# A change to a kernel

A Trainium2 kernel in raw Bass. Each change is traced through the code before it is run; then its result is given, and at the end why.

## The inputs

From the reference program:

~~~python
D_MODEL = 1024
BATCH = 1
SEQ = 512
DEPTH = 2
N_A_LAYERS = DEPTH // 2
N_B_LAYERS = DEPTH - N_A_LAYERS
PLE_DIM = 256
NORM_EPS = 1e-6
DN_HEADS = 8
DN_DK = 128
DN_DV = 128
DN_CONV = 4
DN_CHUNK = 64
DN_QK = DN_HEADS * DN_DK
DN_V = DN_HEADS * DN_DV
DN_IN = 2 * DN_QK + 2 * DN_V + 2 * DN_HEADS
DIL_CONFIGS = ((128, 1), (512, 4), (2048, 16))
N_ATT_GROUPS = len(DIL_CONFIGS)
HEAD_DIM = 128
Q_PER_GROUP = 4
KV_PER_GROUP = 2
Q_REP = Q_PER_GROUP // KV_PER_GROUP
ATT_BLOCK = 128
ALIBI_MAX = 8.0
Q_WIDTH = N_ATT_GROUPS * Q_PER_GROUP * HEAD_DIM
KV_WIDTH = N_ATT_GROUPS * 2 * KV_PER_GROUP * HEAD_DIM
ATT_OUT = Q_PER_GROUP * HEAD_DIM
MOE_GROUPS = 4
MOE_EXPERTS_PER_GROUP = 8
MOE_EXPERTS = MOE_GROUPS * MOE_EXPERTS_PER_GROUP
MOE_TOPK = 2
MOE_HIDDEN = 512
MOE_BLOCK = 128
kernel_name = 'yoco_deltanet_dilated_hmoe'
~~~

The reference program's inputs, by name, type and shape:

~~~text
x: float32 [1, 512, 1024]
p: float32 [2, 1, 512, 256]
a_norm: float32 [1, 1024]
a_w_in: float32 [1, 1024, 4112]
a_conv: float32 [1, 4, 3072]
a_A_log: float32 [1, 8]
a_dt_bias: float32 [1, 8]
a_o_norm: float32 [1, 128]
a_w_out: float32 [1, 1024, 1024]
kv_norm: float32 [1024]
w_kv: float32 [1024, 1536]
k_norm: float32 [3, 128]
b_norm: float32 [1, 1024]
b_w_q: float32 [1, 1024, 1536]
b_q_norm: float32 [1, 3, 128]
b_w_out: float32 [1, 512, 1024]
ffn_norm: float32 [2, 1024]
w_router_group: float32 [2, 1024, 4]
b_router_group: float32 [2, 4]
w_router_expert: float32 [2, 1024, 32]
b_router_expert: float32 [2, 32]
w1: float32 [2, 32, 1024, 512]
w3: float32 [2, 32, 1024, 512]
w2: float32 [2, 32, 512, 1024]
ple_norm: float32 [2, 1024]
w_ple_gate: float32 [2, 1024, 1024]
w_ple_proj: float32 [2, 256, 1024]
~~~

## The kernel

This version passes the check below. Parts that the changes do not touch are left out, as marked.

~~~python
from contextlib import ExitStack
import concourse.bass as bass
from concourse import mybir
import numpy as np
F32 = mybir.dt.float32
BF16 = mybir.dt.bfloat16
I32 = mybir.dt.int32
ACT = mybir.ActivationFunctionType
ALU = mybir.AluOpType
AX = mybir.AxisListType
P = 128
D = 1024
SEQ = 512
NT = SEQ // P
DC = D // P
HALF = 512
EPS = 1e-6
PLE = 256
HEADS, DK = 8, 128
# ... lines 20 to 22 left out
DILS, WINDOW = (1, 4, 16), 128
MG, ME = 4, 8
EXPERTS = MG * ME
PAIRS = EXPERTS // 2
FF = 512
FC = FF // P
SLOTS = 64
BIG = 1e30
NOT_CHOSEN = 65536.0
RING = 6
def wait(eng, sem, value):
    if isinstance(value, int) and value <= 0:
        return
    eng.wait_ge(sem, value)
class Chain:
    def __init__(self, eng, sem, start=0):
        self.eng, self.sem, self.n, self.start = eng, sem, 0, start
    def link(self, ins):
        self.n += 1
        ins.then_inc(self.sem, 1)
        self.eng.wait_ge(self.sem, self.start + self.n)
class Ring:
# ... lines 45 to 53 left out
    def taken(self, slot, sem, value):
        self.takes[slot] += 1
        self.free[slot] = (sem, value)
# ... lines 57 to 59 left out
    pass
def bcast(ap, axis, n):
    shape = list(ap.shape)
    shape.insert(axis, n)
    return ap.unsqueeze(axis).to_broadcast(shape)
# ... lines 65 to 70 stand in the diff
    if slot < RING:
        return k.ring[:, slot, :]
    return k.ring2[:, slot - RING, :] if slot < RING + 2 else k.ring3[:, slot - RING - 2, :]
def pieces_in_slot(slot):
    return (PAIRS * PIECES - 1 - slot) // SLOTS_IN_RING + 1
def load_expert_pair(k, layer, pair, load):
    for m, (w, chunks) in enumerate(((k.w1, DC), (k.w3, DC), (k.w2, FC))):
        src = w[layer].rearrange("(q e) (p c) n -> q p e (c n)", e=2, c=chunks)
# ... lines 79 to 83 left out
def prefetch_experts(sp, k, layer, slots=range(RING)):
# ... lines 85 to 88 left out
def gate(k, layer, half):
# ... lines 90 to 94 left out
def norm_semaphores(k, tag):
    s = Net()
    (s.ss, s.ss_odd, s.var, s.std, s.rstd, s.xn, s.xn_odd, s.turned, s.xnT, s.xnT_odd) = (
        k.sem(f"{tag}_{name}") for name in
        ("ss", "ss_odd", "var", "std", "rstd", "xn", "xn_odd", "turned", "xnT", "xnT_odd"))
    return s
def norm_chunk(pe, s, c):
    pe.wait_ge(s.xnT_odd if c % 2 else s.xnT, c // 2 + 1)
def norm_scalar(act, k, s, gain, fresh=True, meanwhile=None, banks=DC):
    if fresh:
        norm_scalar_rows(act, k, s)
    if meanwhile:
        meanwhile()
    for c in range(1, DC, 2):
        act.wait_ge(s.turned, c + 1)
        act.activation(k.xnT[:, c, :], k.bank[c % banks][:, :], ACT.Copy, scale=gain[:, c:c + 1]).then_inc(s.xnT_odd, 1)
def norm_scalar_rows(act, k, s, arrived=None, tiles=range(0, NT, 2)):
    for t in tiles:
        if arrived:
            act.wait_ge(*arrived[t])
        act.activation(k.xn[:, t, :], k.H[:, t, :], ACT.Square, accum_out=k.ss[:, t:t + 1]).then_inc(s.ss, 1)
    act.wait_ge(s.var, 1)
    act.activation(k.std[:, :], k.var[:, :], ACT.Sqrt).then_inc(s.std, 1)
    act.wait_ge(s.rstd, 1)
    for t in range(1, NT, 2):
        act.activation(k.xn[:, t, :], k.H[:, t, :], ACT.Copy, scale=k.rstd[:, t:t + 1]).then_inc(s.xn_odd, 1)
def load_sqrt_table(act, k):
    act.activation(k.scrap[:, :], k.eps, ACT.Sqrt)
def norm_vector(dve, k, s, gain, fresh=True, banks=DC):
    if fresh:
        norm_vector_rows(dve, k, s)
    for c in range(0, DC, 2):
        dve.wait_ge(s.turned, c + 1)
        dve.tensor_scalar(k.xnT[:, c, :], k.bank[c % banks][:, :], gain[:, c:c + 1], None,
                          ALU.mult).then_inc(s.xnT, 1)
def norm_vector_rows(dve, k, s, arrived=None, tiles=range(1, NT, 2)):
    for t in tiles:
        if arrived:
            dve.wait_ge(*arrived[t])
        dve.tensor_tensor_reduce(k.xn[:, t, :], k.H[:, t, :], k.H[:, t, :], 1.0, 0.0, ALU.mult, ALU.add,
                                 accum_out=k.ss[:, t:t + 1]).then_inc(s.ss_odd, 1)
    dve.wait_ge(s.ss_odd, len(tiles))
    dve.wait_ge(s.ss, NT - len(tiles))
    dve.tensor_scalar(k.var[:, :], k.ss[:, :], 1.0 / D, EPS, ALU.mult, ALU.add).then_inc(s.var, 1)
    dve.wait_ge(s.std, 1)
    dve.reciprocal(k.rstd[:, :], k.std[:, :]).then_inc(s.rstd, 1)
# ... lines 141 to 146 stand in the diff
            pe.wait_ge(s.xn_odd if t % 2 else s.xn, t // 2 + 1)
        for c in chunks:
            if t == 0 and c >= banks:
                norm_chunk(pe, s, c - banks)
            last = pe.transpose(k.bank[c % banks][:, t * P:(t + 1) * P], k.xn[:, t, c::DC], k.ident)
            if t == NT - 1:
                last.then_inc(s.turned, 1)
def gate_semaphores(k):
    g = norm_semaphores(k, "dg")
    g.x = [(k.sem(f"dg_x{t}"), 16) for t in range(NT)]
    (g.early, g.late, g.cb, g.ab, g.eb, g.shifted, g.es, g.ln, g.eA, g.glog, g.sums, g.eG, g.diff, g.steps,
     g.acts) = (
        k.sem(f"dg_{name}") for name in
        ("early", "late", "cb", "ab", "eb", "shifted", "es", "ln", "eA", "glog", "sums", "eG", "diff", "steps",
         "acts"))
    return g
def gates_tensor(pe, k, g):
    pe.wait_ge(g.early, k.n_early)
    norm_tensor(pe, k, g)
    norm_chunk(pe, g, DC - 2)
    norm_chunk(pe, g, DC - 1)
    for t in range(NT):
        for c in range(DC):
            last = pe.matmul(k.bank[2][:, t * 2 * HEADS:(t + 1) * 2 * HEADS], k.xnT[:, c, t * P:(t + 1) * P],
                             k.w_ab[:, c, :], start=(c == 0), stop=(c == DC - 1))
    last.then_inc(g.ab, 1)
def gates_sums(pe, k, g):
# ... lines 174 to 176 left out
    pe.matmul(k.bank[3][:, NT * HEADS:2 * NT * HEADS], k.ones, glog, start=True, stop=True).then_inc(g.sums, 1)
def gates_scalar(act, k, g):
    norm_scalar_rows(act, k, g, g.x)
    act.wait_ge(g.early, k.n_early)
    norm_scalar(act, k, g, k.g_a, fresh=False)
    act.activation(k.consts_b[:, 0, :], k.ones, ACT.Copy).then_inc(g.cb, 1)
    act.activation(k.consts_b[:, 1, :], k.before, ACT.Copy).then_inc(g.cb, 1)
# ... lines 184 to 186 left out
    act.activation(k.beta[:, :, :], ab[:, :, 0:HEADS], ACT.Exp, scale=-1.0).then_inc(g.eb, 1)
    act.activation(k.sp[:, :, :], k.sp[:, :, :], ACT.Exp, scale=-1.0).then_inc(g.es, 1)
    act.wait_ge(g.es, 1)
    act.activation(k.sp[:, :, :], k.sp[:, :, :], ACT.Ln, bias=1.0).then_inc(g.ln, 1)
    act.wait_ge(g.sums, 1)
# ... lines 192 to 197 left out
def gates_vector(dve, k, g):
    norm_vector_rows(dve, k, g, g.x)
    dve.wait_ge(g.early, k.n_early)
    norm_vector(dve, k, g, k.g_a, fresh=False)
# ... lines 202 to 229 left out
FIRST_LEVEL = BLOCK.bit_length() - 1
# ... lines 231 to 236 left out
def delta_semaphores(k):
    s = Net()
    (s.proj_qk, s.proj_vz, s.conv, s.conv_v, s.cstep, s.sil, s.sil_v, s.sil_z, s.sq, s.ssq, s.grow, s.gB,
     s.clip, s.ln, s.rn, s.qkn, s.grams, s.turned, s.dec, s.eg, s.kt, s.L, s.A, s.qg, s.vstep, s.zeroed,
     s.exported, s.blocks, s.init, s.inv, s.flipped, s.returned, s.C, s.tok, s.v_turned, s.X, s.Xs, s.Y, s.Vs,
     s.Z, s.Ts, s.W, s.nW, s.u, s.us, s.dS, s.St, s.o, s.osq, s.oss, s.ln_o, s.rn_o, s.og_step, s.og) = (
         k.sem(f"dn_{name}") for name in
# ... lines 244 to 248 left out
    s.qk_landed = [k.sem(f"dn_qk_landed{i}") for i in range(2)]
    s.vz_landed = [k.sem(f"dn_vz_landed{i}") for i in range(2)]
    s.inverse = [k.sem(f"dn_inverse{i}") for i in range(2)]
    return s
def invert_blocks(pool, k, s, g):
    part = slice(64 * g, 64 * (g + 1))
    L = k.Lb[part, :].rearrange("p (i j) -> p i j", i=BLOCK)
    T = k.Tb[part, :].rearrange("p (i j) -> p i j", i=BLOCK)
# ... lines 257 to 271 left out
def delta(k, loads, following):
    g = gate_semaphores(k)
    done, added = k.sem("dn_done"), k.sem("dn_added")
    s = delta_semaphores(k)
    R = k.R
    bank = k.bank
# ... lines 278 to 283 left out
    with nc_block(k) as block:
        @block.tensor
        def _(pe):
# ... lines 287 to 332 left out
            def keys(h, rest):
# ... lines 334 to 356 left out
                last.then_inc(s.turned, 1)
# ... lines 358 to 361 left out
            def recur(h, rest):
                T, V = k.T[:, h % 2, :, :], k.V[:, h % 2, :, :]
# ... lines 364 to 398 left out
                for t in range(NT):
                    last = pe.matmul(tile(bank[3], t), V[:, t, :], k.vb[:, t, :], start=True, stop=(t == 0),
                                     skip_group_check=True)
# ... lines 402 to 415 left out
                    last = pe.matmul(tile(bank[7], t), k.us[:, t, :], k.A[:, h, t, :], start=(t == 0), stop=True,
                                     skip_group_check=True)
# ... lines 418 to 449 left out
        def _(dve):
# ... lines 451 to 522 left out
            def recur(h):
                T, V = k.T[:, h % 2, :, :], k.V[:, h % 2, :, :]
                for l in range(JOINS):
# ... lines 526 to 531 left out
                    else:
                        dve.wait_ge(s.Z, h + 1)
                        even = blocks(T, FIRST_LEVEL, 0)
                        dve.tensor_copy(even, blocks(bank[5], FIRST_LEVEL, 0)).then_inc(s.Ts, 1)
# ... lines 536 to 538 left out
                    odd = blocks(V, FIRST_LEVEL + l, 1)
                    dve.tensor_tensor(odd, odd, blocks(bank[4], FIRST_LEVEL + l, 1), ALU.subtract).then_inc(s.Vs, 1)
                if h:
                    outputs(h - 1)
                for t in range(NT - 1):
# ... lines 544 to 547 left out
                    else:
                        dve.wait_ge(s.St, 3 * h + t)
                        dve.scalar_tensor_tensor(new, old, head_of(k.eGlast, h)[:, t:t + 1], tile(bank[4], t),
                                                 ALU.mult, ALU.add).then_inc(s.St, 1)
# ... lines 552 to 567 left out
            for u in range(2 * NT):
                dve.wait_ge(done, u + 1)
                out = k.H[:, u % NT, u // NT * HALF:(u // NT + 1) * HALF]
                dve.tensor_tensor(out, out, bank[OUT_BANKS[u]][:, :], ALU.add).then_inc(added, 1)
        @block.scalar
        def _(act):
            def silu_qk(h):
                if h >= 2:
                    act.wait_ge(s.qg, h - 1)
                    act.wait_ge(s.turned, h - 1)
# ... lines 578 to 580 left out
                for j in range(2):
                    act.wait_ge(s.sil, 2 * h + j + 1)
                    act.activation(k.sqr[:, j, :], k.qk[:, h % 2, j, :], ACT.Square).then_inc(s.sq, 1)
# ... lines 584 to 591 left out
            def keys(h):
# ... lines 593 to 595 left out
                for j in range(2):
                    act.wait_ge(s.ln, 2 * h + j + 1)
                    act.activation(k.rnorm[:, j, :], k.rnorm[:, j, :], ACT.Exp, scale=-0.5).then_inc(s.rn, 1)
                act.wait_ge(s.clip, 2 * h + 1)
                act.activation(k.L[:, h, :, :], k.L[:, h, :, :], ACT.Exp, scale=-1.0).then_inc(s.dec, 1)
# ... lines 601 to 608 left out
                act.wait_ge(s.turned, h + 1)
                act.activation(k.kt[:, h, :, :], four(bank[6][:, :]), ACT.Copy).then_inc(s.kt, 1)
            def root(h):
                act.wait_ge(s.oss, h + 1)
                act.activation(k.rnorm[:, 2, :], bank[2][:, :], ACT.Ln, bias=k.eps[:, 0:1],
                               scale=1.0 / DK).then_inc(s.ln_o, 1)
                act.wait_ge(s.ln_o, h + 1)
                act.activation(k.rnorm[:, 2, :], k.rnorm[:, 2, :], ACT.Exp, scale=-0.5).then_inc(s.rn_o, 1)
            def recur(h):
# ... lines 618 to 620 left out
                act.activation(k.nWT[:, :], bank[6][:, :], ACT.Copy, scale=-1.0).then_inc(s.nW, 1)
                for t in range(NT):
                    act.wait_ge(s.u, 4 * h + t + 1)
                    act.activation(k.us[:, t, :], tile(bank[3], t), ACT.Copy).then_inc(s.us, 1)
                act.wait_ge(s.o, h + 1)
                act.activation(k.osq[:, :], bank[7][:, :], ACT.Square).then_inc(s.osq, 1)
# ... lines 627 to 637 left out
        def _(pool):
# ... lines 639 to 644 left out
        def _(sp):
# ... lines 646 to 711 left out
def feature_semaphores(k, tag):
    s = norm_semaphores(k, tag)
    (s.proj, s.sq, s.sums, s.ln, s.rn, s.out, s.scaled, s.vproj, s.v) = (
        k.sem(f"{tag}_{name}") for name in
        ("proj", "sq", "sums", "ln", "rn", "out", "scaled", "vproj", "v"))
    return s
def attend_semaphores(k):
    s = Net()
    (s.S, s.biased, s.peak, s.exp, s.inv, s.prob, s.turned, s.PTa, s.PTb, s.O, s.out, s.dist, s.w_out, s.done,
     s.added) = (
        k.sem(f"at_{name}") for name in
# ... lines 723 to 725 left out
def square(act, k, s, n, bank):
    act.wait_ge(s.proj, n + 1)
    if n >= 2:
        act.wait_ge(s.sums, n - 1)
    act.activation(k.sqr[:, n % 2, :], bank[:, :], ACT.Square).then_inc(s.sq, 1)
def root(act, k, s, n, bank):
    act.wait_ge(s.sums, n + 1)
    if n >= 2:
        act.wait_ge(s.out, n - 1)
    act.activation(k.rnorm[:, n % 2, :], bank[:, :], ACT.Ln, bias=k.eps, scale=1.0 / HD).then_inc(s.ln, 1)
    act.wait_ge(s.ln, n + 1)
    act.activation(k.rnorm[:, n % 2, :], k.rnorm[:, n % 2, :], ACT.Exp, scale=-0.5).then_inc(s.rn, 1)
# ... lines 738 to 741 left out
def scaled_head(dve, k, s, n, out, bank, gain, by_residue):
# ... lines 743 to 745 left out
        out, bank, rnorm = in_residues(out), residues(bank[:, :]), residues(rnorm)
    else:
        bank = bank[:, :]
    dve.scalar_tensor_tensor(out, bank, gain, rnorm, ALU.mult, ALU.mult).then_inc(s.out, 1)
class Keys:
# ... lines 751 to 757 left out
    def tensor(self, pe):
        k, s, bank = self.k, self.s, self.k.bank
        norm_tensor(pe, k, s)
        def sums(j):
# ... lines 762 to 764 left out
            pe.matmul(bank[4 + j % 2][:, :], k.ones, k.sqr[:, j % 2, :], start=True, stop=True).then_inc(s.sums, 1)
# ... lines 766 to 792 left out
        k, s, bank = self.k, self.s, self.k.bank
# ... lines 794 to 800 left out
        k, s, bank = self.k, self.s, self.k.bank
# ... lines 802 to 812 left out
def attention(k, load_out, following):
    kv, q, s = feature_semaphores(k, "kf"), feature_semaphores(k, "qf"), attend_semaphores(k)
    keys = Keys(k, kv)
    bank, R = k.bank, k.R
# ... lines 817 to 830 left out
    with nc_block(k) as block:
        @block.tensor
        def _(pe):
            def sums(n):
                pe.wait_ge(q.sq, n + 1)
                wait(pe, q.ln, n)
                pe.matmul(bank[SUMS][:, :], k.ones, k.sqr[:, n % 2, :], start=True, stop=True).then_inc(q.sums, 1)
# ... lines 838 to 871 left out
            def turn(b):
# ... lines 873 to 876 left out
                last.then_inc(s.turned, 1)
# ... lines 878 to 934 left out
        def _(dve):
            def scaled(n):
                scaled_head(dve, k, q, n, k.qT[:, head_of_query(n), :], bank_of(n), gain_of(n), True)
            def biased(b):
# ... lines 939 to 941 left out
                if b >= 2:
                    dve.wait_ge(s.turned, b - 1)
# ... lines 944 to 954 left out
            def normalise(b):
                dve.wait_ge(s.exp, b + 1)
                dve.reciprocal(k.inv[:, b % 2:b % 2 + 1], k.total[:, b % 2:b % 2 + 1]).then_inc(s.inv, 1)
# ... lines 958 to 960 left out
            def add(out_bank, u, times):
# ... lines 962 to 966 left out
                dve.tensor_tensor(out, out, out_bank[:, :], ALU.add).then_inc(s.added, 1)
# ... lines 968 to 974 left out
            for b in range(-2, NB):
                if 0 <= b + 1 < NB:
                    biased(b + 1)
                if b >= 0:
                    dve.wait_ge(s.turned, b + 1)
# ... lines 980 to 986 left out
                if b >= HALVES:
                    add(bank[(b - HALVES) % 2], b - HALVES, b - HALVES + 1)
            for u in range(2 * NT):
                add(bank[FINAL[u]], u, 2 * NT + u + 1)
        @block.scalar
        def _(act):
            def exps(b):
                act.wait_ge(s.peak, b + 1)
                sc = k.sc[:, b % 2, :]
                act.activation(sc, sc, ACT.Exp, bias=k.peak[:, b % 2:b % 2 + 1],
                               accum_out=k.total[:, b % 2:b % 2 + 1]).then_inc(s.exp, 1)
            keys.scalar(act)
            norm_scalar(act, k, q, k.g_b, fresh=False)
# ... lines 1000 to 1003 left out
            for b in range(-2, NB):
                if b >= 0:
                    act.wait_ge(s.turned, b + 1)
                    wait(act, s.O, b)
                    act.activation(k.PTa, bank[TURNED][:, :], ACT.Copy).then_inc(s.PTa, 1)
# ... lines 1009 to 1012 left out
                if b >= 0:
                    act.wait_ge(s.O, b + 1)
                    act.activation(k.aoT[:, blocks[b][0], blocks[b][1]::4], bank[OUT][:, 0:P],
                                   ACT.Copy).then_inc(s.out, 1)
# ... lines 1017 to 1019 left out
        @block.sync
        def _(sp):
            sp.wait_ge(kv.vproj, 2 * NT)
            load_out(sp, s.w_out, R.landed[5])
            following(sp)
# ... lines 1025 to 1045 stand in the diff
        for u in range(t):
            pe.matmul(out, k.ones_b, k.M[:, u, :], start=(u == 0), stop=False)
        pe.matmul(out, k.before_b, k.M[:, t, :], start=(t == 0), stop=True)
    out = k.bank[1][:, NT * EXPERTS:(NT + 1) * EXPERTS]
    for u in range(NT):
# ... lines 1051 to 1070 stand in the diff
    dve.tensor_tensor(k.gd[:, :, :], gl, bcast(k.gm[:, :], 2, MG), ALU.subtract).then_inc(s.gdiff, 1)
    ch.link(dve.tensor_tensor(k.gq[:, :, :], gl, bcast(k.gm[:, :], 2, MG), ALU.is_equal))
    ch.link(dve.tensor_tensor(k.gq[:, :, :], k.gq[:, :, :], bcast(k.first[:, 0:MG], 1, NT), ALU.mult))
    ch.link(dve.tensor_reduce(k.gs[:, :], k.gq[:, :, :], AX.X, ALU.max))
    ch.link(dve.tensor_tensor(k.gq[:, :, :], k.gq[:, :, :], bcast(k.gs[:, :], 2, MG), ALU.is_equal))
    ch.link(dve.tensor_scalar(k.gq[:, :, :], k.gq[:, :, :], 1.0, BIG, ALU.subtract, ALU.mult))
    ch.link(dve.tensor_tensor(
        el[:, :, :].rearrange("p t (g e) -> p t g e", g=MG),
        lg[:, :, MG:].rearrange("p t (g e) -> p t g e", g=MG),
        bcast(k.gq[:, :, :], 3, ME), ALU.add))
    def best(m, onehot):
        ch.link(dve.tensor_reduce(m, el[:, :, :], AX.X, ALU.max))
        ch.link(dve.tensor_tensor(eq[:, :, :], el[:, :, :], bcast(m, 2, EXPERTS), ALU.is_equal))
        ch.link(dve.tensor_tensor(eq[:, :, :], eq[:, :, :], bcast(k.first[:, 0:EXPERTS], 1, NT), ALU.mult))
        ch.link(dve.tensor_reduce(k.gs[:, :], eq[:, :, :], AX.X, ALU.max))
        ch.link(dve.tensor_tensor(onehot, eq[:, :, :], bcast(k.gs[:, :], 2, EXPERTS), ALU.is_equal))
    best(k.m1[:, :], k.oh1[:, :, :])
    ch.link(dve.scalar_tensor_tensor(el[:, :, :], k.oh1[:, :, :], -BIG, el[:, :, :], ALU.mult, ALU.add))
    best(k.m2[:, :], k.oh2[:, :, :])
    dve.tensor_tensor(k.ed[:, :], k.m2[:, :], k.m1[:, :], ALU.subtract).then_inc(s.ediff, 1)
    dve.tensor_tensor(k.M[:, :, :], k.oh1[:, :, :], k.oh2[:, :, :], ALU.add).then_inc(s.chosen, 1)
    dve.wait_ge(s.chosen, 1)
    ch.link(dve.tensor_scalar(k.rank[:, :, :], k.M[:, :, :], NOT_CHOSEN, NOT_CHOSEN, ALU.mult, ALU.subtract))
# ... lines 1094 to 1099 stand in the diff
    ch.link(dve.tensor_reduce(k.gs[:, :], k.ge[:, :, :], AX.X, ALU.add))
    dve.wait_ge(s.eexp, 1)
    ch.link(dve.scalar_tensor_tensor(k.gs[:, :], k.e2[:, :], 1.0, k.gs[:, :], ALU.add, ALU.mult))
    ch.link(dve.reciprocal(k.c1[:, :], k.gs[:, :]))
    ch.link(dve.tensor_tensor(k.c2[:, :], k.c1[:, :], k.e2[:, :], ALU.mult))
    ch.link(dve.tensor_tensor(k.oh1[:, :, :], k.oh1[:, :, :], bcast(k.c1[:, :], 2, EXPERTS), ALU.mult))
    ch.link(dve.tensor_tensor(k.oh2[:, :, :], k.oh2[:, :, :], bcast(k.c2[:, :], 2, EXPERTS), ALU.mult))
    ch.link(dve.tensor_tensor(k.Wt[:, :, :], k.oh1[:, :, :], k.oh2[:, :, :], ALU.add))
    parts = k.aux[:, :, :, 2:8].rearrange("p t q (e s) -> p t q e s", e=2)
    weights = k.Wt[:, :, :].rearrange("p t (q e) -> p t q e", e=2)
    ch.link(dve.tensor_copy(parts[:, :, :, :, 0], weights))
    ch.link(dve.tensor_tensor(weights, weights, parts[:, :, :, :, 0], ALU.subtract))
    ch.link(dve.tensor_copy(parts[:, :, :, :, 1], weights))
    dve.tensor_tensor(parts[:, :, :, :, 2], weights, parts[:, :, :, :, 1], ALU.subtract).then_inc(s.parts, 1)
def count_passes(dve, k, s, layer):
    ch = s.chain
    total = k.bank[1][:, NT * EXPERTS:(NT + 1) * EXPERTS]
# ... lines 1117 to 1119 left out
    dve.tensor_scalar(k.extra[:, layer:layer + 1], k.most_i[:, :], SLOTS.bit_length() - 1,
                      None, ALU.logical_shift_right).then_inc(s.extra, 1)
def store_rows(sp, k, s, layer):
    sp.dma_start(k.token[:, :], k.tokens).then_inc(s.tokens, 16)
    for t in range(NT):
        sp.wait_ge(s.xn_odd if t % 2 else s.xn, t // 2 + 1)
        sp.dma_start(k.rows[layer][t * P:(t + 1) * P, :], k.xn[:, t, :]).then_inc(s.stored, 16)
def expert_semaphores(k, tag):
    s = Net()
    (s.slots, s.shift, s.ids, s.weighed, s.held, s.index, s.weight, s.weight_now, s.xg, s.xturned, s.xT, s.half0, s.half2,
     s.half4, s.h1, s.h3, s.silu, s.hidden, s.hidden_turned, s.hT, s.yps, s.y, s.hi, s.rest, s.mid, s.low, s.Sb,
     s.spread, s.added, s.fetching) = (
         k.sem(f"{tag}_{name}") for name in
# ... lines 1133 to 1152 left out
        last = pe.matmul(k.bank[4][:, 0:2], k.slot1h[:, t, :],
                         k.aux[:, t, bass.ds(pair, 1), 0:2].rearrange("p q s -> p (q s)"),
                         start=(t == 0), stop=(t == NT - 1))
# ... lines 1156 to 1158 left out
        last = pe.matmul(k.bank[5][:, 0:6], k.slot1h[:, t, :],
                         k.aux[:, t, bass.ds(pair, 1), 2:8].rearrange("p q s -> p (q s)"),
                         start=(t == 0), stop=(t == NT - 1))
    last.then_inc(s.weighed, 1)
def place_slots(dve, k, s, pair, i, alone=False):
    dve.wait_ge(s.ids, i + 1)
    held = k.held[:, bass.ds(pair, 1)]
    dve.tensor_reduce(held, k.bank[4][:, 0:2], AX.X, ALU.add).then_inc(s.held, 1)
# ... lines 1167 to 1174 left out
        last = dve.tensor_reduce(k.slot_weight[half, bass.ds(pair, 1)], k.bank[5][half, 3 * e:3 * e + 3], AX.X, ALU.add)
    last.then_inc(s.weight, 1)
def fetch_rows(pool, k, s, layer, i, alone=False):
# ... lines 1178 to 1180 left out
    pool.sem_inc(s.fetching, 1)
# ... lines 1182 to 1190 left out
        last = pe.transpose(k.bank[4 + half][:, c * P:(c + 1) * P], k.xg[:, 4 * half + c::DC], k.ident)
    last.then_inc(s.xturned, 1)
def evacuate_rows(dve, k, s, layer, i, half):
    dve.wait_ge(s.xturned, 2 * i + half + 1)
    gain = k.g_ffn[:, layer, 4 * half:4 * half + 4]
    dve.tensor_tensor(k.xT[:, 4 * half:4 * half + 4, :],
                      k.bank[4 + half][:, :].rearrange("p (c n) -> p c n", c=4),
                      bcast(gain, 2, P), ALU.mult).then_inc(s.xT, 1)
# ... lines 1199 to 1214 left out
def split_results(dve, k, s, i):
    for n in range(2):
        y, parts = halves_of(k, n)
        dve.wait_ge(s.hi, 2 * i + n + 1)
        dve.tensor_tensor(y, y, parts[0], ALU.subtract).then_inc(s.rest, 1)
    for n in range(2):
        y, parts = halves_of(k, n)
        dve.wait_ge(s.mid, 2 * i + n + 1)
        dve.tensor_tensor(parts[2], y, parts[1], ALU.subtract).then_inc(s.low, 1)
def add_results(dve, k, s, i, js):
    for j in js:
# ... lines 1226 to 1228 left out
        dve.tensor_tensor(out, out, k.bank[6 + j % 2][:, :], ALU.add).then_inc(s.added, 1)
def add_last(dve, k, s, i):
    for m in range(2 * NT):
# ... lines 1232 to 1234 left out
        dve.tensor_tensor(out, out, k.bank[m % 4][:, :], ALU.add).then_inc(s.added, 1)
# ... lines 1236 to 1262 left out
        at = half * DC // 2 + c
# ... lines 1264 to 1270 left out
        last = pe.transpose(k.bank[0][:, c * P:(c + 1) * P], k.h[:, c::FC], k.ident)
    last.then_inc(s.hidden_turned, 1)
def expert_down(pe, k, s, i, memory, arrived, alone=False):
# ... lines 1274 to 1276 left out
    for c in range(FC):
# ... lines 1278 to 1281 left out
        for n in range(2):
            for e in range(2):
                last = pe.matmul(k.bank[2 + n][e * SLOTS:(e + 1) * SLOTS, :], k.hT[:, c, e * SLOTS:(e + 1) * SLOTS],
                                 w[:, e, c % 2, n * HALF:(n + 1) * HALF], start=(c == 0), stop=(c == FC - 1),
                                 skip_group_check=True)
# ... lines 1287 to 1290 left out
def expert_scalar(act, k, s, i, alone=False):
    before = (lambda sem, value: None) if alone else (lambda sem, value: wait(act, sem, value))
# ... lines 1293 to 1296 left out
    act.activation(k.hT[:, :, :], k.bank[0][:, :].rearrange("p (c n) -> p c n", c=FC), ACT.Copy).then_inc(s.hT, 1)
# ... lines 1298 to 1300 left out
    for n in range(2):
        y, parts = halves_of(k, n)
        act.wait_ge(s.yps, 2 * i + n + 1)
        act.activation(y, k.bank[2 + n][:, :], ACT.Copy, scale=k.weight_now[:, 0:1]).then_inc(s.y, 1)
        act.wait_ge(s.y, 2 * i + n + 1)
        act.activation(parts[0], y, ACT.Copy).then_inc(s.hi, 1)
    for n in range(2):
        y, parts = halves_of(k, n)
        act.wait_ge(s.rest, 2 * i + n + 1)
        act.activation(parts[1], y, ACT.Copy).then_inc(s.mid, 1)
# ... lines 1311 to 1313 left out
def experts_tensor(pe, k, s, r, layer):
    R = k.R
    landed = landed_counts(k, layer)
    def pair(j, q, first=False, last=False):
        i = TURN * j + q
        memory = lambda m: slot_memory(k, piece_slot(q, m)[0])
        def arrived(m):
            slot, time = piece_slot(q, m)
            sem, base = landed[slot]
            pe.wait_ge(sem, j * (16 * TURN * PIECES // SLOTS_IN_RING) + (base + 16 * (time + 1)))
# ... lines 1324 to 1333 left out
        if first:
            pe.wait_ge(r.extra, 1)
# ... lines 1336 to 1353 left out
    pe.wait_ge(r.parts, 1)
# ... lines 1355 to 1363 left out
    pair(turns, 0, last=True)
# ... lines 1365 to 1414 left out
def experts_loads(sp, k, s, r, layer):
    landed = [sem for sem, _ in landed_counts(k, layer)]
    def load_of(j, q, pieces=range(PIECES)):
        def load(m, src):
# ... lines 1419 to 1422 left out
            if j is not None and n >= SLOTS_IN_RING:
                sem, count = ended(s, n - SLOTS_IN_RING)
                sp.wait_ge(sem, j * (TURN * (2 if sem is s.yps else 1)) + count)
            elif j is not None:
                sem, count = ended(s, TURN * PIECES + n - SLOTS_IN_RING)
                sp.wait_ge(sem, (j - 1) * (TURN * (2 if sem is s.yps else 1)) + count)
# ... lines 1429 to 1436 left out
    sp.wait_ge(r.logits, 1)
# ... lines 1438 to 1446 left out
def more_semaphores(k, layer):
    s = expert_semaphores(k, f"my{layer}")
    s.landed, s.done, s.reloaded = (k.sem(f"my{layer}_{name}") for name in ("landed", "done", "reloaded"))
    return s
def more_experts(eng, k, s, r, layer, body, first=None, then=None):
    eng.wait_ge(r.extra, 1)
    extra = eng.value_load(k.extra[0:1, layer:layer + 1], min_val=0, max_val=SEQ // SLOTS - 1)
    with eng.If(extra > 0):
        if first:
            first()
        with eng.Fori(0, extra) as p:
# ... lines 1458 to 1461 left out
        if then:
            eng.wait_ge(s.done, extra * PAIRS + 1)
# ... lines 1464 to 1478 left out
    spread(pe, k, s, i, range(NT), alone=True)
    spread(pe, k, s, i, range(NT, 2 * NT), alone=True)
def more_vector(dve, k, s, layer, i, pair):
# ... lines 1482 to 1488 left out
    split_results(dve, k, s, i)
    add_results(dve, k, s, i, range(2 * NT))
    dve.wait_ge(s.shift, i + 1)
    dve.wait_ge(s.added, 8 * i + 8)
# ... lines 1493 to 1500 stand in the diff
    w = k.w_p.rearrange("p (c n) -> p c n", c=2)
    for c in range(2):
        last = pe.matmul(k.bank[4 + j % 4][:, :], k.pT[:, c, t * P:(t + 1) * P],
                         w[:, c, n * HALF:(n + 1) * HALF], start=(c == 0), stop=(c == 1))
# ... lines 1505 to 1514 stand in the diff
        else:
            R.arrived(pe, GATE)
        w = (k.ring3[:, 0, :], R.flat(GATE))[n].rearrange("p (c n) -> p c n", c=DC)
        for t in range(NT):
            j = n * NT + t
# ... lines 1520 to 1525 stand in the diff
                last = from_p(pe, k, j)
# ... lines 1527 to 1542 stand in the diff
        dve.tensor_tensor(k.sg[:, j % 2, :], k.sg[:, j % 2, :], k.bank[4 + j % 4][:, :],
                          ALU.mult).then_inc(s.prod, 1)
        dve.wait_ge(s.prod, j + 1)
        out = k.H[:, t, n * HALF:(n + 1) * HALF]
        dve.tensor_tensor(out, out, k.sg[:, j % 2, :], ALU.add).then_inc(s.sum, 1)
def feed_forward(k, layer, following):
# ... lines 1549 to 1553 left out
    settled = [(s.added, 8 * (PAIRS - 1) + 2 * (t + 1)) for t in range(NT)]
    by_scalar, by_vector = (0, 1, 2), (3,)
    with nc_block(k) as block:
        @block.tensor
        def _(pe):
# ... lines 1559 to 1567 left out
            from_p(pe, k, 3).then_inc(e.early, 1)
# ... lines 1569 to 1573 left out
            embed_tensor(pe, k, e)
        @block.vector
        def _(dve):
            route_vector(dve, k, r, layer)
            experts_vector(dve, k, s, r, layer)
# ... lines 1579 to 1585 stand in the diff
            route_scalar(act, k, r, layer)
            experts_scalar(act, k, s)
# ... lines 1588 to 1597 stand in the diff
        def _(sp):
            def more(slot, src):
                sp.dma_start(of_both(slot_memory(k, slot)), src).then_inc(m.landed, 16)
            experts_loads(sp, k, s, r, layer)
# ... lines 1602 to 1605 left out
            sp.dma_start(*gate(k, layer, 0)).then_inc(e.gates, 16)
            sp.wait_ge(*ended(s, (PAIRS - 1) * PIECES + GATE))
            sp.dma_start(*gate(k, layer, 1)).then_inc(k.R.landed[GATE], 16)
            more_experts(sp, k, m, r, layer, lambda i, pair: load_expert_pair(k, layer, pair, more),
                         first=lambda: sp.wait_ge(*s.gate_landed),
                         then=lambda: sp.dma_start(*gate(k, layer, 1)).then_inc(m.reloaded, 16))
            if following:
                following(sp)
            else:
                for t in range(NT):
                    sp.wait_ge(e.sum, NT + t + 1)
                    sp.dma_start(k.out_t[:, t, :], k.H[:, t, :]).then_inc(k.s_out, 16)
# ... lines 1618 to 1620 left out
def host_distances():
    j = np.arange(P)
    dist = (4 * j[:, None] - np.arange(-3, SEQ)[None, :]).astype(np.float32)
    parts = [np.where((dist >= 0) & (dist <= WINDOW), dist, BIG)]
    steps = j[:, None] - j[None, :]
    for every in (1, 4):
        parts.append(np.where((steps >= 0) & (steps % every == 0), 4.0 * steps, BIG))
    return np.concatenate(parts, axis=1).astype(np.float32)
CONSTS = (("ident", P), ("ones", P), ("iota", SLOTS), ("first", EXPERTS), ("eps", 1), ("place", 2 * NT))
# ... lines 1630 to 1651 left out
def build(nc, t, out):
    with ExitStack() as ctx:
# ... lines 1654 to 1661 left out
        def sem(name):
            k.sems.append(nc.alloc_semaphore(name=name))
            return k.sems[-1]
        k.sem = sem
        k.bank = [ctx.enter_context(nc.psum_tensor(f"bank{i}", [P, HALF], F32)) for i in range(8)]
# ... lines 1667 to 1670 left out
        k.H = sb("H", [P, NT, D])
        k.ring2 = sb("ring2", [P, 2, 4096])
        k.xnT = k.ring2[:, 0, :].rearrange("p (c n) -> p c n", c=DC)
        k.xn = k.ring2[:, 1, :].rearrange("p (t d) -> p t d", t=NT)
# ... lines 1675 to 1678 left out
        k.ident, k.ones, k.iota, k.first, k.eps, k.place = (
            k.consts[:, int(end) - n:int(end)] for (_, n), end in zip(CONSTS, ends))
# ... lines 1681 to 1687 left out
        k.g_ffn = sb("g_ffn", [P, 2, DC])
        k.g_ple = sb("g_ple", [P, 2, DC])
        (k.ss, k.var, k.std, k.rstd) = (
            sb(name, [P, NT]) for name in
            ("ss", "var", "std", "rstd"))
        k.w_router = sb("w_router", [P, 2, DC, MG + EXPERTS])
        k.b_router = sb("b_router", [P, 2, MG + EXPERTS])
        k.extra = sb("extra", [P, 2], I32)
        k.s_out = k.sem("stored")
        k.R = Ring(k.ring, [k.sem(f"landed{i}") for i in range(RING)])
        k.landed_more = [k.sem(f"landed_more{i}") for i in range(SLOTS_IN_RING - RING)]
# ... lines 1699 to 1709 left out
        with phase():
# ... lines 1711 to 1721 left out
            early = [
# ... lines 1723 to 1743 left out
            def loads(sp, g, weights):
                x = t["x"][0].rearrange("(t p) d -> p t d", p=P)
                for n in range(NT):
                    sp.dma_start(k.H[:, n, :], x[:, n, :]).then_inc(*g.x[n])
                for dst, src in early:
                    sp.dma_start(dst, src).then_inc(g.early, 16)
# ... lines 1750 to 1786 left out
        for layer in range(2):
            with phase():
# ... lines 1789 to 1791 left out
                k.Wt, k.rank = (sb(name, [P, NT, EXPERTS]) for name in ("Wt", "rank"))
                k.y = sb("y", [P, D])
                k.el, k.eq, k.oh1, k.oh2 = (
                    k.y[:, n * NT * EXPERTS:(n + 1) * NT * EXPERTS].rearrange("p (t e) -> p t e", t=NT)
                    for n in range(4))
                k.lg, k.gd, k.gq, k.ge = (
                    k.y[:, at:at + NT * n].rearrange("p (t e) -> p t e", t=NT)
                    for at, n in ((HALF, MG + EXPERTS), (HALF + 256, MG), (HALF + 320, MG), (HALF + 384, MG)))
                k.M = sb("M", [P, NT, EXPERTS], BF16)
# ... lines 1801 to 1804 left out
                k.held = sb("held", [P, PAIRS])
                k.token = sb("token", [P, SEQ])
                k.slot_weight = sb("slot_weight", [P, PAIRS])
                k.weight_now = sb("weight_now", [P, 1])
                k.index = sb("index", [P, 1], I32)
# ... lines 1810 to 1815 stand in the diff
                k.ring3 = sb("ring3", [P, 2, 4096])
                k.w_p = k.ring3[:, 1, 0:2048]
                k.pT = k.ring3[:, 1, 2048:2048 + 2 * SEQ].rearrange("p (c n) -> p c n", c=2)
                feed_forward(k, layer, load_kv if layer == 0 else None)
# ... lines 1820 to 1853 left out
    data = {name: _np.ascontiguousarray(inputs[name]) for name in _INS}
# ... lines 1855 to 1879 left out
~~~

## The check

Each version is built for the chip and then run in the instruction-level simulator with its race detector on. The run must end, and the outputs must be finite and agree with the reference within bounds. A version can fail by a data race, a semaphore race, a deadlock, NaN or inf, wrong values, a read of memory that it has not written, or a refusal by the build. The simulator fills memory that was never written with NaN and refuses most reads of bytes that still belong to an earlier tile.

## Change 1, to the kernel above

~~~diff
--- before.py
+++ after.py
@@ -65,6 +65,7 @@
 PIECES, SLOTS_IN_RING = 6, 10
 TURN = 5
 GATE = 0
+LOGITS, ODD = MG + EXPERTS, 64
 def piece_slot(q, m):
     return (PIECES * q + m) % SLOTS_IN_RING, (PIECES * q + m) // SLOTS_IN_RING
 def slot_memory(k, slot):
@@ -141,6 +142,34 @@
     dve.wait_ge(s.rstd, 1)
     for t in range(0, NT, 2):
         dve.tensor_scalar(k.xn[:, t, :], k.H[:, t, :], k.rstd[:, t:t + 1], None, ALU.mult).then_inc(s.xn, 1)
+def squares_scalar(act, k, s, t):
+    act.activation(k.xn[:, t, :], k.H[:, t, :], ACT.Square, accum_out=k.ss[:, t:t + 1]).then_inc(s.ss, 1)
+def squares_vector(dve, k, s, t):
+    dve.tensor_tensor_reduce(k.xn[:, t, :], k.H[:, t, :], k.H[:, t, :], 1.0, 0.0, ALU.mult, ALU.add,
+                             accum_out=k.ss[:, t:t + 1]).then_inc(s.ss_odd, 1)
+def variance(dve, k, s, by_scalar, by_vector):
+    dve.wait_ge(s.ss_odd, by_vector)
+    dve.wait_ge(s.ss, by_scalar)
+    dve.tensor_scalar(k.var[:, :], k.ss[:, :], 1.0 / D, EPS, ALU.mult, ALU.add).then_inc(s.var, 1)
+def deviation(act, k, s):
+    act.wait_ge(s.var, 1)
+    act.activation(k.std[:, :], k.var[:, :], ACT.Sqrt).then_inc(s.std, 1)
+def inverse_deviation(dve, k, s):
+    dve.wait_ge(s.std, 1)
+    dve.reciprocal(k.rstd[:, :], k.std[:, :]).then_inc(s.rstd, 1)
+def raw_chunk_scalar(act, k, s, c, gain, banks):
+    act.wait_ge(s.turned, c + 1)
+    act.activation(k.xnT[:, c, :], k.bank[c % banks][:, :], ACT.Copy, scale=gain[:, c:c + 1]).then_inc(s.xnT_odd, 1)
+def raw_chunk_vector(dve, k, s, c, gain, banks):
+    dve.wait_ge(s.turned, c + 1)
+    dve.tensor_scalar(k.xnT[:, c, :], k.bank[c % banks][:, :], gain[:, c:c + 1], None, ALU.mult).then_inc(s.xnT, 1)
+def turn_residual(pe, k, s, banks):
+    for c in range(DC):
+        if c >= banks:
+            norm_chunk(pe, s, c - banks)
+        for t in range(NT):
+            last = pe.transpose(k.bank[c % banks][:, t * P:(t + 1) * P], k.H[:, t, c::DC], k.ident)
+        last.then_inc(s.turned, 1)
 def norm_tensor(pe, k, s, fresh=True, chunks=range(DC), banks=DC):
     for t in range(NT):
         if fresh:
@@ -1025,21 +1054,24 @@
 def route_semaphores(k, layer):
     s = norm_semaphores(k, f"rt{layer}")
     (s.stored, s.tokens, s.logits, s.gdiff, s.gexp, s.ediff, s.eexp, s.chosen, s.ranks, s.most, s.steps, s.places,
-     s.parts, s.extra) = (
+     s.parts, s.extra, s.sums, s.cleared, s.both, s.even, s.odd) = (
         k.sem(f"rt{layer}_{name}") for name in
         ("stored", "tokens", "logits", "gdiff", "gexp", "ediff", "eexp", "chosen", "ranks", "most", "steps", "places",
-         "parts", "extra"))
+         "parts", "extra", "sums", "cleared", "both", "even", "odd"))
     return s
 def route_tensor(pe, k, s, layer):
-    norm_tensor(pe, k, s)
-    norm_chunk(pe, s, 2)
-    norm_chunk(pe, s, 3)
+    turn_residual(pe, k, s, DC)
     for c in range(DC):
         norm_chunk(pe, s, c)
-        for t in range(NT):
-            last = pe.matmul(k.bank[t][:, 0:MG + EXPERTS], k.xnT[:, c, t * P:(t + 1) * P],
-                             k.w_router[:, layer, c, :], start=(c == 0), stop=(c == DC - 1))
-    last.then_inc(s.logits, 1)
+        last = pe.matmul(k.bank[c % 2][c % 2 * ODD:c % 2 * ODD + LOGITS, :], k.w_router[:, layer, c, :], k.xnT[:, c, :],
+                         start=(c < 2), stop=(c >= DC - 2), skip_group_check=True)
+    last.then_inc(s.sums, 1)
+    pe.wait_ge(s.both, 1)
+    pe.wait_ge(s.even, 1)
+    pe.wait_ge(s.odd, 1)
+    for t in range(NT):
+        pe.matmul(k.bank[2 + t][:, 0:LOGITS], k.by_expert[0:ODD + LOGITS, t * P:(t + 1) * P], k.both[0:ODD + LOGITS, :],
+                  start=True, stop=True).then_inc(s.logits, 1)
     pe.wait_ge(s.chosen, 1)
     for t in range(NT):
         out = k.bank[1][:, t * EXPERTS:(t + 1) * EXPERTS]
@@ -1051,20 +1083,46 @@
         last = pe.matmul(out, k.ones_b, k.M[:, u, :], start=(u == 0), stop=(u == NT - 1))
     last.then_inc(s.ranks, 1)
 def route_scalar(act, k, s, layer):
-    norm_scalar(act, k, s, k.g_ffn[:, layer, :])
+    gain = k.g_ffn[:, layer, :]
+    for t in range(0, NT, 2):
+        squares_scalar(act, k, s, t)
+        raw_chunk_scalar(act, k, s, t + 1, gain, DC)
+    deviation(act, k, s)
+    for c in range(5, DC, 2):
+        raw_chunk_scalar(act, k, s, c, gain, DC)
+    act.wait_ge(s.rstd, 1)
+    for t in range(1, NT, 2):
+        act.activation(k.xn[:, t, :], k.H[:, t, :], ACT.Copy, scale=k.rstd[:, t:t + 1]).then_inc(s.xn_odd, 1)
+    act.wait_ge(s.sums, 1)
+    act.wait_ge(s.cleared, 1)
+    act.activation(k.by_expert[0:LOGITS, :], k.bank[0][0:LOGITS, :], ACT.Copy).then_inc(s.even, 1)
     act.wait_ge(s.gdiff, 1)
     act.activation(k.ge[:, :, :], k.gd[:, :, :], ACT.Exp).then_inc(s.gexp, 1)
     act.wait_ge(s.ediff, 1)
     act.activation(k.e2[:, :], k.ed[:, :], ACT.Exp).then_inc(s.eexp, 1)
 def route_vector(dve, k, s, layer):
     lg, el, eq = k.lg, k.el, k.eq
-    norm_vector(dve, k, s, k.g_ffn[:, layer, :])
+    gain = k.g_ffn[:, layer, :]
+    for t in range(1, NT, 2):
+        squares_vector(dve, k, s, t)
+        raw_chunk_vector(dve, k, s, t - 1, gain, DC)
+    variance(dve, k, s, NT // 2, NT // 2)
+    raw_chunk_vector(dve, k, s, 4, gain, DC)
+    inverse_deviation(dve, k, s)
+    raw_chunk_vector(dve, k, s, 6, gain, DC)
+    dve.wait_ge(s.rstd, 1)
+    for t in range(0, NT, 2):
+        dve.tensor_scalar(k.xn[:, t, :], k.H[:, t, :], k.rstd[:, t:t + 1], None, ALU.mult).then_inc(s.xn, 1)
+    dve.wait_ge(s.sums, 1)
+    odd = slice(ODD, ODD + LOGITS)
+    dve.tensor_copy(k.by_expert[odd, :], k.bank[1][odd, :]).then_inc(s.odd, 1)
     ch = s.chain = Chain(dve, s.steps)
     places = k.place.rearrange("p (t s) -> p t s", t=NT)
     dve.tensor_copy(k.aux[:, :, :, 0:2], bcast(places, 2, PAIRS)).then_inc(s.places, 1)
-    dve.wait_ge(s.logits, 1)
     for t in range(NT):
-        logits = dve.tensor_tensor(lg[:, t, :], k.bank[t][:, 0:MG + EXPERTS], k.b_router[:, layer, :], ALU.add)
+        dve.wait_ge(s.logits, t + 1)
+        logits = dve.scalar_tensor_tensor(lg[:, t, :], k.bank[2 + t][:, 0:LOGITS], k.rstd[:, t:t + 1],
+                                          k.b_router[:, layer, :], ALU.mult, ALU.add)
     ch.link(logits)
     gl = lg[:, :, 0:MG]
     ch.link(dve.tensor_reduce(k.gm[:, :], gl, AX.X, ALU.max))
@@ -1094,6 +1152,10 @@
     dve.wait_ge(s.ranks, 1)
     raw = k.bank[1][:, 0:NT * EXPERTS].rearrange("p (t e) -> p t e", t=NT)
     ch.link(dve.tensor_tensor(k.rank[:, :, :], k.rank[:, :, :], raw, ALU.add))
+def route_pool(pool, k, s):
+    pool.memset(k.by_expert[32:ODD, :], 0.0).then_inc(s.cleared, 1)
+    pool.wait_ge(s.cleared, 1)
+    pool.tensor_tensor(k.both[:, :], k.ident[:, 0:LOGITS], k.ident[:, ODD:ODD + LOGITS], ALU.add).then_inc(s.both, 1)
 def weigh_tokens(dve, k, s):
     ch = s.chain
     dve.wait_ge(s.gexp, 1)
@@ -1493,8 +1555,8 @@
     dve.sem_inc(s.done, 1)
 def embed_semaphores(k, layer):
     s = norm_semaphores(k, f"pe{layer}")
-    (s.gate, s.sig, s.prod, s.sum, s.p, s.early, s.gates) = (
-        k.sem(f"pe{layer}_{name}") for name in ("gate", "sig", "prod", "sum", "p", "early", "gates"))
+    (s.gate, s.sig, s.prod, s.sum, s.p, s.early, s.gates, s.settled) = (
+        k.sem(f"pe{layer}_{name}") for name in ("gate", "sig", "prod", "sum", "p", "early", "gates", "settled"))
     return s
 def from_p(pe, k, j):
     n, t = j // NT, j % NT
@@ -1505,10 +1567,10 @@
     return last
 def embed_tensor(pe, k, s):
     R = k.R
-    norm_tensor(pe, k, s, chunks=range(4), banks=4)
-    norm_tensor(pe, k, s, chunks=range(4, DC), banks=4)
-    norm_chunk(pe, s, DC - 2)
-    norm_chunk(pe, s, DC - 1)
+    pe.wait_ge(s.settled, 1)
+    turn_residual(pe, k, s, 4)
+    norm_chunk(pe, s, DC - 4)
+    norm_chunk(pe, s, DC - 3)
     for n in range(2):
         if n == 0:
             pe.wait_ge(s.gates, 16)
@@ -1520,6 +1582,10 @@
             if j >= 4:
                 pe.wait_ge(s.prod, j - 3)
             for c in range(DC):
+                if j < 4 and c == 0:
+                    norm_chunk(pe, s, (DC - 4 + j) % DC)
+                if j == 0:
+                    norm_chunk(pe, s, c)
                 last = pe.matmul(k.bank[j % 4][:, :], k.xnT[:, c, t * P:(t + 1) * P], w[:, c, :],
                                  start=(c == 0), stop=(c == DC - 1))
             if j >= 4:
@@ -1527,16 +1593,20 @@
             last.then_inc(s.gate, 1)
     R.taken(GATE, s.gate, 2 * NT)
 def embed_scalar(act, k, s, layer):
-    norm_scalar(act, k, s, k.g_ple[:, layer, :], fresh=False, banks=4)
+    for c in range(1, DC, 2):
+        raw_chunk_scalar(act, k, s, c, k.g_ple[:, layer, :], 4)
+    act.wait_ge(s.rstd, 1)
     for j in range(2 * NT):
         act.wait_ge(s.gate, j + 1)
         if j >= 2:
             act.wait_ge(s.sum, j - 1)
-        act.activation(k.sg[:, j % 2, :], k.bank[j % 4][:, :], ACT.Sigmoid).then_inc(s.sig, 1)
+        act.activation(k.sg[:, j % 2, :], k.bank[j % 4][:, :], ACT.Sigmoid,
+                       scale=k.rstd[:, j % NT:j % NT + 1]).then_inc(s.sig, 1)
     if layer == 0:
         load_sqrt_table(act, k)
 def embed_vector(dve, k, s, layer):
-    norm_vector(dve, k, s, k.g_ple[:, layer, :], fresh=False, banks=4)
+    for c in range(0, DC, 2):
+        raw_chunk_vector(dve, k, s, c, k.g_ple[:, layer, :], 4)
     for j in range(2 * NT):
         n, t = j // NT, j % NT
         dve.wait_ge(s.sig, j + 1)
@@ -1579,7 +1649,11 @@
             dve.wait_ge(s.added, 8 * PAIRS)
             dve.sem_inc(m.done, 1)
             more_experts(dve, k, m, r, layer, lambda i, pair: more_vector(dve, k, m, layer, i, pair))
-            norm_vector_rows(dve, k, e, settled, by_vector)
+            dve.sem_inc(e.settled, 1)
+            for t in by_vector:
+                squares_vector(dve, k, e, t)
+            variance(dve, k, e, len(by_scalar), len(by_vector))
+            inverse_deviation(dve, k, e)
             embed_vector(dve, k, e, layer)
         @block.scalar
         def _(act):
@@ -1588,10 +1662,14 @@
             more_experts(act, k, m, r, layer, lambda i, pair: expert_scalar(act, k, m, i, alone=True),
                          then=lambda: act.activation(k.h[:, 0:1], k.eps, ACT.Sqrt))
             load_sqrt_table(act, k)
-            norm_scalar_rows(act, k, e, settled, by_scalar)
+            for t in by_scalar:
+                act.wait_ge(*settled[t])
+                squares_scalar(act, k, e, t)
+            deviation(act, k, e)
             embed_scalar(act, k, e, layer)
         @block.gpsimd
         def _(pool):
+            route_pool(pool, k, r)
             experts_fetch(pool, k, s, r, layer)
             more_experts(pool, k, m, r, layer, lambda i, pair: fetch_rows(pool, k, m, layer, i, alone=True))
         @block.sync
@@ -1810,6 +1888,7 @@
                 k.xg = sb("xg", [P, D])
                 k.xT = sb("xT", [P, DC, 2 * SLOTS])
                 k.sg = sb("sg", [P, 2, HALF])
+                k.by_expert, k.both = k.sg[:, 0, :], k.sg[:, 1, 0:LOGITS]
                 k.h, k.hT = k.sg[:, 0, :], k.sg[:, 1, :].rearrange("p (c n) -> p c n", c=FC)
                 k.Sb = sb("Sb", [P, SEQ], BF16)
                 k.yp = sb("yp", [P, 2, D], BF16)
~~~

### Trace

1. Hunks in order.
 - Constants `LOGITS` = 36 and `ODD` = 64.
 - Helpers: squares, variance, deviation, chunk evacuation, and `turn_residual`, which transposes `k.H` instead of `k.xn`.
 - Route semaphores gain `sums, cleared, both, even, odd`.
 - `route_tensor`: router weights become stationary. Even chunks sum in bank 0 at partitions 0-35 and odd chunks in bank 1 at 64-99. An add-and-transpose matmul then goes to banks 2-5.
 - `route_scalar` and `route_vector`: reordered, with `rstd` applied to the logits.
 - New `route_pool`: a memset and a sum of identity slices.
 - Embed: semaphore `settled`, raw transposes over 4 banks, `rstd` as sigmoid scale, new chunk waits.
 - `feed_forward`: squares unrolled, `route_pool` called. `by_expert` and `both` are views of `k.sg`.

2. Route transposes. With `banks` = 8, `c >= banks` is never true, so chunks 0..7 go to banks 0..7 and the count of `turned` is c+1 after chunk c. Chunk 1 waits for 2, chunk 7 for 8. `xnT` counts chunks 0, 2, 4, 6 and `xnT_odd` counts 1, 3, 5, 7, both in ascending order, which is what `c // 2 + 1` assumes. H is read at block entry, where the old squares also read it without a wait. Closed.

3. Can ACT and DVE block each other? ACT does square 0, chunk 1, square 2, chunk 3, then waits for `var`. DVE does square 1, chunk 0, square 3, chunk 2, then waits for `ss_odd` 2 and `ss` 2. Both are reachable because PE waits for nobody during the transposes. DVE gives `var`, does chunk 4 and waits for `std`. ACT gives `std`, does 5 and 7 and waits for `rstd`. DVE gives `rstd`, then does chunk 6. No cycle.

4. Does scratch in `k.xn` collide with the normalised rows? ACT squares write tiles 0 and 2, and DVE later overwrites them after `ss` reached 2. DVE squares write 1 and 3. ACT overwrites them after `rstd`, which follows DVE's wait for `ss_odd` 2. The stores still wait for `xn` and `xn_odd`, counted twice each as before.

5. The sums. For c = 0, `k.w_router[:, layer, 0, :]` is [128, 36], the moving operand is [128, 512], and the output is bank 0, partitions 0-35: one full bank. c = 1 writes bank 1 at 64-99. Those banks held chunks 0 and 1, and `norm_chunk` for c precedes each matmul, so the reads are over. `start=(c < 2)` gives one start per bank, and c = 2..7 accumulate without it. The Trainium skill's PSUM page says the zero region is the bank times the written quadrants, so the start in bank 1 cannot clear bank 0. Does M = 36 at partition 64 fit? It covers quadrants 2 and 3, ending at 100, and the start at 64 is an allowed column tile. Legal by what is stated.

6. Are all 100 contraction rows written? Pool clears partitions 32-63 and increments `cleared`. ACT copies bank 0 to rows 0-35 after `sums` and `cleared`, so the overlap 32-35 is ordered. DVE writes rows 64-99. Rows 36-63 stay zero. PE waits for `both`, `even`, `odd`. `both` follows `cleared` on Pool, so the clear is covered too. Pool reads only SBUF: `ident[:, 0:36]` and `ident[:, 64:100]`. Row p < 36 has its one at column p, row 64+p at column p, and rows 36-63 are zero. The product therefore gives token by expert, even plus odd. Closed by the three waits.

7. Banks 2-5 held chunks 2-5, and PE waited for every chunk before `sums`, so they are free. DVE waits `t + 1` for bank 2+t. Its `scalar_tensor_tensor` has one PSUM tensor, one SBUF tensor and `rstd[:, t:t + 1]`, ready after the explicit wait. Scaling after a linear map equals the old normalisation, and the bias is added afterwards, so the values agree up to fp32 rounding.

8. Bank 1 is rewritten for ranks after `chosen`. That DVE increment follows DVE's copy from bank 1 and all logit reads. PE also waited for `odd` itself. Later pair work in banks 4 and 5 comes after this wait on PE, so the move of logits from banks 0-3 to 2-5 meets no early writer.

9. `sp.wait_ge(r.logits, 1)` in `experts_loads` used to mean all logits; now it means only t = 0. Could a load overwrite `xnT` too early? The reads of `xnT` are the `sums` matmuls, earlier on PE, and the tensor engine page says matmuls complete in program order. `logits` is also behind `sums` through `even`. For `xn`, PE no longer reads it; its reader is the row store. The guard of that slot on `stored` stands in lines left out, so nothing is concluded from it beyond the fact that a DMA reader existed before too.

10. Views in `k.sg`: `by_expert` shares bytes with `k.h`, and `both` with `hT`. Expert writes to `h` follow first-layer expert matmuls, later on PE than the logit matmuls; `hT` follows the transposes of `h`. The Pool memset is the first write of the block. No printed line writes `sg` earlier.

11. Embed, start. DVE waits for `s.added` 8 * PAIRS, and each extra pass waits for its own `added`, before `sem_inc(e.settled, 1)`. So although that increment is not tied to an add, the adds have finished. PE's transposes of H then begin. ACT squares tiles 0-2 and DVE tile 3, and `variance` gets 3 and 1. ACT gives `std` before its chunks and DVE gives `rstd` before its own; no dependence on PE, no cycle.

12. Four banks: c = 4 waits for chunk 0, c = 7 for chunk 3. Then chunks 4 and 5 are awaited. For j = 0, bank 0 held chunk 4: awaited. j = 1: chunk 5. j = 2: chunk 6, and j = 3: chunk 7, by `(DC - 4 + j) % DC`. At j = 0 each chunk c is awaited before its matmul, so all eight are known for j = 1..7. j = 4 needs `prod` 1, as before.

13. Sigmoid scale: rows of bank j % 4 are tokens of tile j % 4, and `rstd[:, j % NT:...]` matches. j = 7 takes column 3. ACT waits for `e.rstd`. H is overwritten by DVE after `sig`, which is after `gate`, which is after all transposes on PE; the squares of ACT were awaited through `ss`. `rstd` is rewritten only after `std`, which follows ACT's route reads of it.

14. Removed waits: `e.xn` and `e.xn_odd` are no longer incremented. The only printed waiters for embed were in `norm_tensor`, now removed there.

15. Weighing: no fault follows from the printed lines. The riskiest new access is the read of `by_expert[0:100]` with its cleared gap, closed by PE's waits for `both`, `even`, `odd`; next is the earlier `logits` count, closed by PE order. What remains is the 36-row output at partition 64 and unseen waits. The forecast is a pass.

Verdict before the run: it passes the check (chance of passing: 86 in 100).

### Result

The version passed the check. It also gave the right result on a Trainium2 chip.

## Why change 1 passed

A near version failed with a data race:

~~~text
RaceCondition: Serialization hazard (Pool instruction with Q7 core 0 writing SBUF partitions 32-47 then Pool instruction with Q7 core 2 writing SBUF partitions 32-47): the earlier instruction is Pool instruction #134 and engine Pool is only synchronized with Pool instructions through #133 when the current instruction issues; two Q7 cores both reading, or both writing, the same 16 SBUF partitions at the same time can corrupt data and hang the Pool engine (seen on trn2 hardware). Make the Pool engine wait for the earlier instruction's completion before it issues the current one.
Earlier instruction:
[cut]
~~~

From that version to this one:

~~~diff
--- before.py
+++ after.py
@@ -1155,4 +1155,5 @@
 def route_pool(pool, k, s):
     pool.memset(k.by_expert[32:ODD, :], 0.0).then_inc(s.cleared, 1)
+    pool.wait_ge(s.cleared, 1)
     pool.tensor_tensor(k.both[:, :], k.ident[:, 0:LOGITS], k.ident[:, ODD:ODD + LOGITS], ALU.add).then_inc(s.both, 1)
 def weigh_tokens(dve, k, s):
~~~

The easiest place to break is `route_pool`. `pool.memset(k.by_expert[32:ODD, :], 0.0)` starts at partition 32, so Q7 core 0 writes 32-47 and core 1 writes 48-63. The next Pool instruction writes `k.both[:, :]` from partition 0, so there core 2 writes 32-47 and core 3 writes 48-63. The bytes differ, since `by_expert` is `k.sg[:, 0, :]` and `both` lies in `k.sg[:, 1, 0:LOGITS]`, but the partitions are the same.

The deciding rule is the message's: two cores must not both write the same 16 partitions at once. The GPSIMD page of the Trainium skill adds that consecutive Pool instructions are no barrier between cores. `pool.wait_ge(s.cleared, 1)` makes Pool wait for the memset's completion before it issues the sum. The near version differs only by lacking that line. Its message names Pool instruction #134, core 0 then core 2, partitions 32-47. That fits the memset and the sum; the printed message cuts the text of the instructions, but the one added line, a wait between these two on the memset's semaphore, removes the fault.

The same semaphore also orders ACT's copy into rows 0-35 after the clear, since both write rows 32-35, and PE's `both` wait then covers the cleared rows 36-63.

The trace in hindsight. The forecast was right, and step 6 decided it: it found that the 100 contraction rows are all written and that "`both` follows `cleared` on Pool". It used that order only to cover PE's read. It did not quote the Pool wait, nor see that the two Pool writes start at partitions 32 and 0 and so share partitions between different cores; that risk was left unexamined, and step 15 ranked other accesses as riskiest. Step 9 met left-out lines on the `stored` guard, and step 15 kept a doubt over unseen waits. The pass settles for the simulator the 36-row output at partition 64 and those waits; the right result on the chip supports the output placement there too.

To carry over. When two neighbouring Pool compute instructions start at different partitions, count each one's Q7 cores from its own start partition. Where different cores write the same 16 partitions, look for a wait on the first instruction's completion between them, even if the bytes differ.
